# A change to a kernel

A Trainium2 kernel in raw Bass. Each change is traced through the code before it is run; then its result is given, and at the end why.

## The inputs

From the reference program:

~~~python
D_MODEL = 1024
BATCH = 1
SEQ = 1024
DEPTH = 1
HEAD_DIM = 64
SSM_WIDTH = 3 * D_MODEL // 8
FFT_WIDTH = D_MODEL // 4
ATT_WIDTH = D_MODEL - SSM_WIDTH - FFT_WIDTH
SSM_GROUP = 16
SSM_GROUPS = SSM_WIDTH // SSM_GROUP
SSM_STATE = 64
FFT_HEADS = FFT_WIDTH // HEAD_DIM
N_Q_HEADS = ATT_WIDTH // HEAD_DIM
N_KV_HEADS = 2
GQA_GROUP = N_Q_HEADS // N_KV_HEADS
KV_WIDTH = N_KV_HEADS * HEAD_DIM
IN_WIDTH = SSM_WIDTH + FFT_WIDTH + ATT_WIDTH + 2 * KV_WIDTH
WINDOW = 128
BLOCK = 128
KV_SPAN = 3 * BLOCK
D_FF = ((8 * D_MODEL // 3 + 255) // 256) * 256
DT_MIN = 1e-3
DT_MAX = 1e-1
RMS_EPS = 1e-6
NEG_INF = -1e30
PLE_DIM = 256
A_Q_HEADS = 8
A_KV_HEADS = 2
A_GROUP = A_Q_HEADS // A_KV_HEADS
A_WINDOW = 128
B_HEADS = 8
B_PATTERNS = ((128, 1), (512, 4), (2048, 16))
N_HEADS_TOTAL = A_Q_HEADS + B_HEADS
A_Q = A_Q_HEADS * HEAD_DIM
A_KV = A_KV_HEADS * HEAD_DIM
B_W = B_HEADS * HEAD_DIM
D_IN = A_Q + 2 * A_KV + 3 * B_W
D_MIX = A_Q + B_W
D_FF_2 = 2816
NUM_BUCKETS = 32
def setup_inputs(seed=0):
    out = dict(first_inputs(seed))
    for name, value in second_inputs(seed + 1).items():
        if name != "x":
            out[name + "_2"] = value
    return out
def setup_inputs(seed=0):
    import zlib
    import numpy as np
    out = dict(_drawn_inputs(seed))
    spreads = {}
    factors = {'b_ada': 2.981,
     'lam_re': 64.0,
     'log_dt': 24.352,
     'conv_b': 8.0,
     'ffn1_post_g_2': 3.534,
     'sinks_2': 8.0,
     'ffn2_pre_g_2': 3.091,
     'ffn2_post_g_2': 4.49,
     'ple_pre_g_2': 23.616,
     'lam_im': 8.0,
     'b_re': 8.0,
     'b_im': 8.0,
     'c_re': 8.0,
     'c_im': 8.0,
     'ple_post_g_2': 3.883}
    for name, (base, spread) in spreads.items():
        noise = np.random.default_rng([zlib.crc32(name.encode()), seed]).standard_normal(out[name].shape)
        drawn = base * np.exp(spread * noise) if base else spread * noise
        out[name] = __import__('jax').numpy.asarray(drawn.astype(out[name].dtype))
    for name, factor in factors.items():
        out[name] = (out[name] * factor).astype(out[name].dtype)
    return out
~~~

## The kernel

This version passes the check below. Parts that the changes do not touch are left out, as marked.

~~~python
import itertools
from contextlib import ExitStack
import concourse.bass as bass
from concourse import mybir
F32, F32R = mybir.dt.float32, mybir.dt.float32r
ACT, ALU, AX = mybir.ActivationFunctionType, mybir.AluOpType, mybir.AxisListType
P = 128
KB = 1024
SBUF0 = 16512
SEQ, D, HD = 1024, 1024, 64
KT = D // P
TT = SEQ // P
# ... lines 13 to 17 left out
CH = 8
# ... lines 19 to 21 left out
NBUF = 3
BUCKETS = 32
W_B, W_A = 1152, 384
# ... lines 25 to 36 left out
def wait(e, sem, value):
    if not isinstance(value, int) or value > 0:
        e.wait_ge(sem, value)
# ... lines 40 to 44 left out
class Chain:
    def __init__(self, e, sem, base=0, passed=None):
        self.e, self.sem, self.base, self.passed, self.n = e, sem, base, passed, 0
# ... lines 48 to 54 left out
class Tally:
    def __init__(self, e, sem):
        self.e, self.sem, self.n = e, sem, 0
# ... lines 58 to 73 left out
def build(nc, t, out, last=6):
    ctx = ExitStack()
    with ctx:
        def at(name, shape, dt, off):
            return nc.alloc_sbuf_tensor_at(name, shape, dt, offset=SBUF0 + int(off))
        sems = {}
        def S(name):
            if name not in sems:
                sems[name] = ctx.enter_context(nc.semaphore(name))
            return sems[name]
# ... lines 84 to 90 left out
        R1, R2, R3 = 88 * KB, 152 * KB, 200 * KB
# ... lines 92 to 94 left out
        vd = [dram(n, (SEQ, 640)).rearrange("(t p) n -> p t n", p=P) for n in ("vh", "vl")]
# ... lines 96 to 114 left out
        def HI(k, hf, c=slice(None)):
            return hh[hf][:, k, c]
        def LO(k, hf, c=slice(None)):
            return hl1[k // 4][:, k % 4, c] if hf else hl0[:, k, c]
# ... lines 119 to 139 left out
        class Post:
            def __init__(self, n, x, g, tmp, bias=None, y=None):
                self.rows = at(f"px{n}", [P, TT if n == 0 else 4, D], F32, x)
                self.whole = n == 0
                self.g = at(f"pg{n}", [P, D], F32, g)
                self.tmp = at(f"pt{n}", [P, D], F32, tmp)
                self.bias = None if bias is None else at(f"pb{n}", [P, D], F32, bias)
                self.y = None if y is None else at(f"py{n}", [P, D], F32, y)
# ... lines 148 to 152 left out
        PS = ctx.enter_context(nc.psum_tensor("PS", [P, 8, 512], F32))
# ... lines 154 to 164 left out
        G_OUT1 = [seg("out1", "rows", rows(t["w_out"][0]), 4) for _ in range(2)]
# ... lines 166 to 170 left out
        G_OUT2 = [seg("out2", "rows", rows(t["w_out_2"][0]), 4) for _ in range(2)]
# ... lines 172 to 174 left out
        for _ in range(2):
# ... lines 176 to 252 left out
        def rows_dma(e):
            n = 0
            for name, ap in rows_of:
                r, done = VC[name], 0
# ... lines 257 to 472 left out
        def chain_dve(e):
# ... lines 474 to 509 left out
            pr, pi = pw[:, PR:PR + CH + 1, :], pw[:, PI:PI + CH + 1, :]
# ... lines 511 to 521 left out
            e.tensor_scalar(nsk[:], sk[:], -1.0, None, ALU.mult).then_inc(S("nsk"), 1)
            e.memset(junk[:, 0:1], 0.0).then_inc(S("pw"), 1)
        def pw_dve(e, half, src):
            e.wait_ge(S("pw_t"), half + 1)
# ... lines 526 to 563 left out
        POST = [(post_m, grow[0], None, False), (post_f, grow[1], None, False),
# ... lines 565 to 572 left out
        def wait_rows(e, p, T):
            grp, k = T // 4, T % 4
            if k < 3:
                e.wait_ge(S("ng_rdy"), (p * 2 + grp) * 3 + k + 1)
            else:
                e.wait_ge(S("w_used"), NG_G[p][grp] + NG_N[p])
        def n_loads(p):
            return sum(3 if POST[q][2] is not None and POST[q][2] != "gate" else 2 for q in range(p + 1))
        def post_load_act(e, p):
            b, g, bias, _ = POST[p]
            src = t["x"][0] if p == 0 else xs
            wait(e, S("x_st0"), 64 * p)
            wait(e, S("x_st1"), 64 * p)
# ... lines 586 to 596 left out
        def post_sq_act(e, p, T):
            b, _, bias, half = POST[p]
# ... lines 599 to 609 left out
        def post_dve(e, p, T):
            b, _, bias, _ = POST[p]
# ... lines 612 to 629 left out
            e.scalar_tensor_tensor(b.tmp[:], src, stat[:, 2, T:T + 1], b.g[:], ALU.mult, ALU.mult)\
             .then_inc(S("n_tmp"), 1)
            e.wait_ge(S("n_tmp"), p * 8 + T + 1)
# ... lines 633 to 654 left out
        def norm_scale_act(e, n, T):
            e.wait_ge(S("m_r"), n * 8 + T + 1)
            e.activation(xrow(n, T), norm_row(n, T), ACT.Copy, scale=stat[:, 5, T:T + 1]).then_inc(S("m_xn"), 1)
# ... lines 658 to 670 left out
        def norm_set(e, n, q):
# ... lines 672 to 677 left out
            if n > 0 and (k == 0 or q == 1):
                e.wait_ge(S("n_tmp"), n * 8 if hf else n * 8 - 3 + q)
# ... lines 680 to 686 left out
        def first_pe(e, n, units):
            for q in range(3):
                norm_set(e, n, q)
            for h in range(2):
                for u, (ready, lhs, sem) in enumerate(units):
                    if ready is not None:
                        e.wait_ge(S("w_split"), ready + 1)
                    if n and h == 0 and u > 1:
                        e.wait_ge(S("n_tmp"), n * 8 - 3 + u)
# ... lines 696 to 701 left out
                    if h and sem is not None:
# ... lines 703 to 709 left out
        def norm_out_act(e, n, hf):
# ... lines 711 to 715 left out
            for q in range(hf * KT, hf * KT + KT):
# ... lines 717 to 719 left out
                if n > 1:
                    e.activation(HI(k, hf), src, ACT.Copy, scale=g[:, k:k + 1]).then_inc(S("ht_f"), 1)
                    continue
                wait(e, S("ht_lo"), n * 16 + q - 1)
                e.activation(fold[q % 2][:], src, ACT.Identity, scale=g[:, k:k + 1],
                             bias=0.0 if s is None else s[:, k:k + 1]).then_inc(S("ht_f"), 1)
        def norm_out_dve(e, n, hf):
            if n > 0 and hf:
                e.wait_ge(S("n_x"), n * 8)
            for q in range(hf * KT, hf * KT + KT):
                k = q % KT
                e.wait_ge(S("ht_f"), n * 16 + q + 1)
                if n > 1:
                    e.scalar_tensor_tensor(LO(k, hf), PS[:, norm_bank(q), :], NORM[n][0][:, k:k + 1], HI(k, hf).bitcast(F32),
                                           ALU.mult, ALU.subtract).then_inc(S("ht_lo"), 1)
                    continue
                e.tensor_copy(HI(k, hf), fold[q % 2][:]).then_inc(S("ht_hi"), 1)
                e.wait_ge(S("ht_hi"), n * 16 + q + 1)
                e.tensor_tensor(LO(k, hf), fold[q % 2][:], HI(k, hf).bitcast(F32), ALU.subtract).then_inc(S("ht_lo"), 1)
        def three(e, outs, a, bs, start, stop, shared=False):
            for ai, bi, first, end in ((0, 0, True, False), (0, 1, False, False), (1, 0, False, True)):
                for o, b in zip(outs, bs):
                    mm = e.matmul(o, a[ai], b[bi], start=start and first, stop=stop and end, skip_group_check=shared)
            return mm
        def rows_chunk_pe(e, g, b, lhs, free, first, end, p):
            e.wait_ge(S("w_split"), g + 1)
            wh, wl = w_view(b, "rows", "hi"), w_view(b, "rows", "lo")
            for i in range(4):
                if first and free is not None:
# ... lines 749 to 752 left out
                               first and kk == 0, end and kk == 1)
                if end and i < 3 and p is not None:
                    mm.then_inc(S("ng_rdy") if p >= 0 else S("gate_rdy"), 1)
            mm.then_inc(S("w_used"), 1)
# ... lines 757 to 763 stand in the diff
            for grp in range(2):
# ... lines 765 to 773 stand in the diff
                g0 = NG_G[p][grp]
                s0 = DN_S[p] + grp * 11
                def chunk(g, m, j0, first, end):
                    b = (s0 + j0) % 3
                    e.wait_ge(S("a_split"), s0 + 1 + m)
                    lhs = lambda kk, i: (a_hi[b][:, kk, i * P:(i + 1) * P], a_lo[b][:, kk, i * P:(i + 1) * P])
                    rows_chunk_pe(e, g, (g0 + j0) % NBUF, lhs, ("n_tmp", p * 8) if grp else ("s_ev", freed), first, end, p)
# ... lines 781 to 786 left out
        def split_a(e, p, grp, m, j0, act):
            s0 = DN_S[p] + grp * 11
            b = (s0 + j0) % 3
            src = aT[:, grp].rearrange("p (m k) n -> p m k n", k=2)[:, ds(m, 1), :, :].rearrange("p o k n -> p (o k) n")
            if act:
                g = NG_G[p][grp] + m
                wait_alone(e, S("w_used"), g - 2, S("idc"))
                e.activation(a_hi[b][:], src, ACT.Copy).then_inc(S("a_hi"), 1)
            else:
                e.wait_ge(S("a_hi"), s0 + 1 + m)
                e.tensor_tensor(a_lo[b][:], src, a_hi[b][:].bitcast(F32), ALU.subtract).then_inc(S("a_split"), 1)
# ... lines 798 to 864 left out
        def tail_dve(e, p):
# ... lines 866 to 873 left out
                norm_r_dve(e, p + 1, T)
            e.wait_ge(S("m_r"), (p + 1) * 8 + TT)
            for T in (5, 7):
                norm_scale_dve(e, p + 1, T)
# ... lines 878 to 884 stand in the diff
            for T in range(4):
                post_sq_act(e, p, T)
            for T in range(4):
                post_store_act(e, p, T)
# ... lines 889 to 901 left out
        SUMS = {0: (0, 0, 4, P, ALU.add), 3: (0, 0, 4, 0, ALU.add), 4: (4, 0, 4, P, ALU.subtract),
                5: (0, P, 4, P, ALU.add), 6: (0, P, 0, 0, ALU.subtract)}
# ... lines 904 to 906 left out
        class Slots:
            def __init__(self, f):
                b = [(G_UP[f] + i) % NBUF * 16 for i in range(3)]
                at_ = [R2 + (b[p // 4] + p % 4 * 4) * KB for p in range(7)]
                self.lo = [at(f"sl{f}{p}", [P, 4, P], F32R, o) for p, o in enumerate(at_)]
                self.sum = [at(f"ss{f}{p}", [P, 4, P], F32, o) for p, o in enumerate(at_)]
                self.hi = [at(f"sh{f}{p}", [P, 4, P], F32R, o + 2 * KB) for p, o in enumerate(at_)]
                self.raw = [at(f"sr{f}{r}", [P, KT, 256], F32, R2 + (b[2] + r * 8) * KB) for r in range(2)]
            def part(self, c, k, n):
# ... lines 916 to 920 left out
        def slot_free(e, f, c, p):
            if c == 0:
                e.wait_ge(S("w_used"), G_UP[f] + (1 if p < 4 else 2))
# ... lines 924 to 927 left out
        def quick_sp(e, f):
            w = (t["w_up"], t["ffn1_w_gu_2"], t["ffn2_w_gu_2"])[f]
            ap = cols(w)
            for c in range(SN):
                n = f * SN + c
                if c == 0:
                    e.wait_ge(S("w_used"), G_UP[f])
# ... lines 935 to 948 left out
        def turned_sums_pool(e, f):
# ... lines 950 to 952 left out
            for kh in range(2):
                hi, lo = h_part(kh, 0)
                for k in range(4):
                    e.tensor_tensor(x_raw[kh][:, k, :], hi[:, k, :].bitcast(F32), lo[:, k, :].bitcast(F32), ALU.add).then_inc(S("x_p"), 1)
# ... lines 957 to 961 left out
            for k in range(4):
                e.tensor_tensor(x_sum[1][:, k, :], x_raw[1][:, k, :], x_raw[0][:, k, :], ALU.subtract).then_inc(S("x_p"), 1)
# ... lines 964 to 966 left out
            for k in range(4):
                e.tensor_tensor(x_lo[1][:, k, :], x_sum[1][:, k, :], x_hi[1][:, k, :].bitcast(F32), ALU.subtract).then_inc(S("x_p"), 1)
# ... lines 969 to 973 left out
        def turned_sums_dve(e, f):
            n, c0, p0 = NORM_OF[f], 9 * f, XP * f
# ... lines 976 to 979 left out
            e.wait_ge(S("x_sums"), c0 + 1)
# ... lines 981 to 987 left out
            e.tensor_tensor(x_sum[2][:], x_tmp[2][:], x_t22[:], ALU.subtract).then_inc(S("x_sums"), 1)
            e.tensor_tensor(x_raw[0][:], x_raw[0][:], x_tmp[2][:], ALU.add).then_inc(S("x_sums"), 1)
            weight_sum_dve(e, f, 0, 3)
        XP = 28
        TURNED = ((0, 2), (2, 6), (4, 3), (6, 6))
        def turned_high_act(e, f, i):
            p, need = TURNED[i]
            e.wait_ge(S("x_sums"), 9 * f + need)
            if i > 1:
                e.wait_ge(S("w_used"), G_UP[f] + 2)
            src = x_sum[p] if i < 2 else x_raw[3 - i]
            e.activation(X_OF[p][0], src[:], ACT.Copy).then_inc(S("x_h"), 1)
        def turned_low_dve(e, f, i):
            p, _ = TURNED[i]
            e.wait_ge(S("x_h"), 4 * f + i + 1)
            src = x_sum[p] if i < 2 else x_raw[3 - i]
            e.tensor_tensor(X_OF[p][1], src[:], X_OF[p][0].bitcast(F32), ALU.subtract).then_inc(S("x_sums"), 1)
        def weight_sum_dve(e, f, c, p):
            k0, n0, k1, n1, op = SUMS[p]
# ... lines 1007 to 1009 left out
            e.tensor_tensor(s.sum[p][:], s.part(c, k0, n0), s.part(c, k1, n1), op).then_inc(S("s_sum"), 1)
        def weight_high(e, f, c, p):
# ... lines 1012 to 1021 left out
            else:
                e.activation(s.hi[p][:], src, ACT.Copy).then_inc(S("s_hi"), 1)
        def quick_pool(e, f):
            s = slots[f]
            for c in range(SN):
                for p in range(7):
# ... lines 1028 to 1033 left out
                    e.tensor_tensor(s.lo[p][:], src, s.hi[p][:].bitcast(F32), ALU.subtract).then_inc(S("s_op"), 1)
        def up_pe(e, f):
            g0, n = G_UP[f], NORM_OF[f]
            def part(u):
# ... lines 1038 to 1075 left out
        NORM_OF = [1, 2, 4]
# ... lines 1077 to 1097 left out
        def whole_act(e, f, i):
            o = 4 * i
            gate, val = PSr[:, o * 512:(o + 2) * 512], PSr[:, (o + 2) * 512:(o + 4) * 512]
            e.wait_ge(S("w_used"), G_UP[f] + i + 1)
# ... lines 1102 to 1111 left out
        def conv_dve(e, dst, src, i, c, done):
            e.scalar_tensor_tensor(dst[:, 1:], src[:, 0:SEQ - 1], one_of(i, 0, c), dst[:, 1:], ALU.mult, ALU.add).then_inc(S("f_tap"), 1)
            e.wait_ge(S("f_tap"), done + 1)
# ... lines 1115 to 1130 left out
        def up_act(e, f):
# ... lines 1132 to 1144 left out
            for i in range(CL, FT):
# ... lines 1146 to 1153 left out
                e.activation(s[:, 0, 0], bank(0), ACT.Copy).then_inc(S("s_ac"), 1)
                e.activation(s[:, 1, 1], bank(0), ACT.Copy).then_inc(S("s_ac"), 1)
# ... lines 1156 to 1269 left out
        ZS = [(Z1, G_Z1), (Z2, G_Z2)]
        Z_TO_DRAM = [[w for w, s in enumerate(slots) if s[1] in "qkv"] for slots, _ in ZS]
        def z_slots(z):
            slots, _ = ZS[z]
# ... lines 1274 to 1297 left out
        def z_pe(e, z):
            slots, g0 = ZS[z]
            n = 0 if z == 0 else 3
            def part(c, c0, width):
# ... lines 1302 to 1539 left out
        half = lambda ap: ap.rearrange("p (n t) -> p n t", t=CH)
# ... lines 1541 to 1573 left out
        def ssm_oo(e, ta, i):
            g0 = i * GSUB
            wait(e, S("ss_y"), i - 1)
# ... lines 1577 to 1579 left out
            for d in range(2):
# ... lines 1581 to 1589 left out
                e.tensor_tensor(o[:, 1, d], o[:, 1, d], oy[:, 1], ALU.subtract).then_inc(S("ss_oo"), 1)
        def ssm_g(e, ta, i):
            g0 = i * GSUB
            wait(e, S("ss_gp"), 2 * i)
            for d in range(2):
# ... lines 1595 to 1608 left out
                e.tensor_tensor(x[1], gy[:, 1], x[1], ALU.subtract).then_inc(S("ss_g"), 1)
# ... lines 1610 to 1633 left out
        def ssm_scan(e, ta, i):
# ... lines 1635 to 1648 left out
            wait(e, S("ss_y"), i)
# ... lines 1650 to 1654 left out
        def ssm_dve(e):
# ... lines 1656 to 1673 left out
            for q, (m, hf) in enumerate(YL_ORDER):
# ... lines 1675 to 1677 left out
                e.tensor_tensor(half(LO(m, hf)), y_half(m, hf), half(HI(m, hf).bitcast(F32)), ALU.subtract).then_inc(S("ss_yl"), 1)
# ... lines 1679 to 1681 left out
        def gated_dve(e, m):
            e.wait_ge(S("gl_s"), m + 1)
            e.tensor_tensor(half(sig[:, m, :]), half(sig[:, m, :]), yT[:, m].rearrange("p t n -> p n t"), ALU.mult).then_inc(S("gl_y"), 1)
        def gated_low_pool(e, q):
            m, hf = q // 2, q % 2
            e.wait_ge(S("gl_h"), q + 1)
            e.tensor_tensor(LO(m, hf), sig[:, m, hf * 512:hf * 512 + 512], HI(m, hf).bitcast(F32), ALU.subtract).then_inc(S("gl_l"), 1)
        def gated_act(e, q):
            m, hf = q // 2, q % 2
            e.wait_ge(S("gl_y"), m + 1)
            e.activation(HI(m, hf), sig[:, m, hf * 512:hf * 512 + 512], ACT.Copy).then_inc(S("gl_h"), 1)
        def ssm_pe(e):
            def kernel_(i):
                g0 = i * GSUB
                e.wait_ge(S("ss_oo"), 4 * i + 4)
                wait(e, S("ss_kc"), i)
# ... lines 1698 to 1705 left out
            def states(i):
                g0 = i * GSUB
                e.wait_ge(S("ss_g"), 4 * i + 4)
                wait(e, S("ss_d"), i)
# ... lines 1710 to 1719 left out
            def output(i):
# ... lines 1721 to 1723 left out
                wait(e, S("ss_gl"), i)
# ... lines 1725 to 1749 left out
            for m in range(3):
# ... lines 1751 to 1762 left out
                mm.then_inc(S("w_used") if m == 2 else S("gl_mm"), 1)
# ... lines 1764 to 1768 left out
        def ssm_act(e):
            def kernel_(i):
                e.wait_ge(S("ss_k"), i + 1)
                wait(e, S("kd"), 16 * i)
                e.activation(ksb[:, :, 0:240], PS[0:GC, 1:3, :].rearrange("p b (g n) -> p (b g) n", n=256)[:, :, 0:240],
                             ACT.Copy).then_inc(S("ss_kc"), 1)
# ... lines 1775 to 1779 left out
            def output(i):
                e.wait_ge(S("ss_y"), i + 1)
                wait(e, S("yd_st"), 16 * (i - 1))
# ... lines 1783 to 1794 left out
            for m, hf in YH_ORDER:
# ... lines 1796 to 1799 left out
                e.activation(half(HI(m, hf)), y_half(m, hf), ACT.Copy).then_inc(S("ss_yh"), 1)
# ... lines 1801 to 1803 left out
            for m in range(3):
                if m == 2:
                    e.wait_ge(S("w_used"), G_GLU + 1)
                else:
                    e.wait_ge(S("gl_mm"), m + 1)
                e.activation(sig[:, m, :], PSr[:, (m + 1) * SEQ:(m + 2) * SEQ], ACT.Sigmoid).then_inc(S("gl_s"), 1)
                if m == 0:
                    prep_act_end(e)
        def ssm_sp(e):
            def kernel_(i):
# ... lines 1814 to 1817 left out
                wait(e, S("ss_y"), i - 1)
# ... lines 1819 to 1827 left out
                    e.dma_start(yT[r:r + GC, g // 8], yd.rearrange("(t c) g n -> g c t n", c=GC)[g]).then_inc(S(f"row_ld{g // 8}"), 16)
            kernel_(0)
            for i in range(TURNS):
                if i + 1 < TURNS:
# ... lines 1832 to 1839 stand in the diff
            def __init__(self, name, z, heads, h0, ch0, width):
                self.name, self.z, self.heads, self.h0, self.ch0 = name, z, heads, h0, ch0
                self.n = len(heads) * TT
                self.q0, self.k0, self.v0 = (144, 64, 64) if z else (0, 0, 0)
                self.qs = 512 if width <= 512 else 1024
                self.units, self.chunks = [], []
                for m in range(self.n):
                    k0, k1 = heads[m // TT].keys(m % TT)
                    q = []
                    for c in range(k0, k1, 4):
                        q.append((len(self.chunks) + len(q), c, min(c + 4, k1)))
                    self.units.append((heads[m // TT], m % TT, k0, k1, q))
                    self.chunks += q
            def unit_end(self, m):
                return self.ch0 + (self.units[m][4][-1][0] + 1 if m >= 0 else 0)
            def group(self, g):
                us = self.units[4 * g:4 * g + 4]
                return us, min(u[2] for u in us), max(u[3] for u in us)
            def last_unit(self, key, ver):
                return max(i for i, h in enumerate(self.heads) if (h.k_ver if key == "k" else h.v_ver) == ver) * TT + TT
# ... lines 1860 to 1887 stand in the diff
        TURN_BANK = (4, 5, 7)
        oh_b = at("oh_b", [BUCKETS + 1, W_B], F32, 80 * KB + 512)
        oh_a = at("oh_a", [BUCKETS + 1, W_A], F32, 85 * KB)
        relb = at("relb", [BUCKETS, 16], F32, 86 * KB + 512)
        relb1 = at("relb1", [BUCKETS + 1, 16], F32, 87 * KB)
        tst = [at("tst_a", [16, W_A], F32, 74 * KB + 512), at("tst_b", [16, W_B], F32, 76 * KB)]
        PIECES = [(0, 0, W_A)] + [(1, c, min(c + 512, W_B)) for c in range(0, W_B, 512)]
        def tab_pe(e, q):
            k, c, c1 = PIECES[q]
            if q == 0:
                e.wait_ge(S("rb"), 2)
            wait(e, S("tb_ev"), q - 1)
            e.matmul(PS[0:16, 2 + q % 2, 0:c1 - c], relb1[:], (oh_b if k else oh_a)[:, c:c1], start=True, stop=True)\
             .then_inc(S("tb_mm"), 1)
        def tab_act(e, q):
            k, c, c1 = PIECES[q]
            e.wait_ge(S("tb_mm"), q + 1)
            e.activation(tst[k][:, c:c1], PS[0:16, 2 + q % 2, 0:c1 - c], ACT.Copy, scale=8.0).then_inc(S("tb_ev"), 1)
# ... lines 1906 to 1920 left out
        def att_load_q(e, s, a, h):
            d = s.heads[h]
            sem = S(f"at_q{h % 2}")
            if h >= 2:
                e.wait_ge(S("at_s"), s.h0 * TT + (h - 1) * TT)
            for i in range(2):
                e.dma_start(a.q2[h % 2][i * HD:(i + 1) * HD, :].bitcast(F32), qkd[i][d.q_row:d.q_row + HD, :]).then_inc(sem, 16)
            if s is att_bi:
                tab = t["bias1"][d.tab]
            else:
                tab = bass.AP(tensor=tabd.tensor, offset=127 + d.tab * P * W_B, ap=[[W_B - 1, P], [1, d.width]])
            e.dma_start(a.tab[h % 2][:, 0:d.width], tab).then_inc(sem, 16)
        def att_load_k(e, s, a, h):
            d = s.heads[h]
            if h and s.heads[h - 1].k_ver == d.k_ver:
                return
            if d.k_ver >= 2:
                e.wait_ge(S("at_s"), s.h0 * TT + s.last_unit("k", d.k_ver - 2))
            for i in range(2):
                for r in range(2):
                    e.dma_start(a.kk[d.k_ver % 2][i][r * HD:(r + 1) * HD, :].bitcast(F32), qkd[i][d.k_row:d.k_row + HD, :])\
# ... lines 1942 to 1956 stand in the diff
            if s.z == 0:
                e.wait_ge(S("ss_y"), TURNS)
                e.wait_ge(S("ad_mm"), 32)
                for h in range(2):
# ... lines 1961 to 1966 stand in the diff
                e.dma_start(oh_a[:], t["oh_a"]).then_inc(S("oh_ld"), 16)
                e.dma_start(relb[:], t["rel_bias_2"]).then_inc(S("oh_ld"), 16)
                for h in range(2, len(s.heads)):
                    att_load_k(e, s, a, h)
                    att_load_q(e, s, a, h)
                    att_load_v(e, s, a, h)
                return
            for h in range(2, len(s.heads)):
                att_load_k(e, s, a, h)
                att_load_q(e, s, a, h)
                att_load_v(e, s, a, h)
        def att_first_sp(e, s, a):
# ... lines 1979 to 1981 left out
            for q in (q0, q0 + 4):
                e.wait_ge(S(f"z_st{q % 2}"), 32 * (q // 2 + 1))
            att_load_k(e, s, a, 0)
            att_load_q(e, s, a, 0)
# ... lines 1986 to 1991 stand in the diff
            if b == 0:
                e.wait_ge(S(f"at_q{h % 2}"), s.q0 + 48 * (h // 2 + 1))
                e.wait_ge(S(f"at_k{d.k_ver % 2}"), s.k0 + 64 * (d.k_ver // 2 + 1))
            wait(e, S("at_s"), n + m - 1)
            for c in range(k0 * P, k1 * P, 512):
                c1 = min(c + 512, k1 * P)
                o = m % 2 * s.qs + c - k0 * P
                for i, kk in enumerate(a.kk[d.k_ver % 2]):
                    mm = e.matmul(PSr[:, o:o + c1 - c], a.q2[h % 2][:, b * P:(b + 1) * P], kk[:, c:c1],
                                  start=i == 0, stop=i == 1)
            mm.then_inc(S("at_qk"), 1)
        def att_pe(e, s, a):
            n, g_ = s.h0 * TT, s.h0 * 2
            def turn_p(m):
                d, b, k0, k1, chunks = s.units[m]
                e.wait_ge(S("at_dg"), n + m + 1)
                for q, c0, c1 in chunks:
                    if q >= 3:
                        e.wait_ge(S("at_lo"), s.ch0 + q - 2)
                    elif q == 2 and s is att_bi:
                        e.wait_ge(S("gl_s"), 3)
                    for k in range(c0, c1):
# ... lines 2014 to 2035 stand in the diff
                scores(e, s, a, 1)
                scores(e, s, a, 2)
            else:
                e.wait_ge(S("gl_s"), 1)
# ... lines 2040 to 2063 stand in the diff
             .then_inc(S("at_exp"), 1)
        def att_act(e, s, a):
            n, g_ = s.h0 * TT, s.h0 * 2
# ... lines 2067 to 2084 stand in the diff
            for par in range(2):
                e.wait_ge(S(f"z_st{par}"), z_stores(s.z, par))
            for m in range(s.n):
                g = m // 4
# ... lines 2089 to 2101 stand in the diff
            def score(m):
                d, b, k0, k1, _ = s.units[m]
                w, r, j0 = (k1 - k0) * P, m % 8, (k0 - b) * P + d.off
                if m >= 4:
                    e.wait_ge(S("at_tr"), s.unit_end(m - 4))
# ... lines 2107 to 2113 stand in the diff
            def low_(m):
                _, b, _, _, chunks = s.units[m]
                _, kb0, _ = s.group(m // 4)
# ... lines 2117 to 2133 stand in the diff
            if s is att_bi:
                gated_dve(e, 0)
                gated_dve(e, 1)
            score(2)
            for m in range(s.n):
                if m + 1 < s.n:
# ... lines 2140 to 2174 stand in the diff
        p_hi = at("p_hi", [P, 2, SEQ], F32R, 44 * KB)
        p_lo = at("p_lo", [P, 2, SEQ], F32R, 52 * KB)
        def ple_sp(e):
            e.wait_ge(S("a_split"), DN_S[4] + 11)
            e.dma_start(p_nat[:], t["p_2"][0, 0].rearrange("(t p) n -> p t n", p=P)).then_inc(S("oh_ld"), 16)
        def ple_turned_act(e):
            e.wait_ge(S("pl_t"), 1)
            e.activation(p_hi[:].rearrange("p k n -> p (k n)"), PSr[:, 2048:4096], ACT.Copy).then_inc(S("pl_hi"), 1)
        def ple_turned_dve(e):
            e.wait_ge(S("pl_hi"), 1)
            e.tensor_tensor(p_lo[:].rearrange("p k n -> p (k n)"), PSr[:, 2048:4096],
                            p_hi[:].rearrange("p k n -> p (k n)").bitcast(F32), ALU.subtract).then_inc(S("pl_lo"), 1)
        def ple_pe(e):
            norm_half_pe(e, 5, 0)
            e.wait_ge(S("ht_lo"), 16 * 5 + 8)
            p_tiles = lambda grp: lambda kk, i: tuple(v[:, kk, (grp * 4 + i) * P:(grp * 4 + i + 1) * P] for v in (p_hi, p_lo))
            def gate_tiles(m, tiles):
# ... lines 2192 to 2195 left out
                for i in tiles:
                    if m == 0:
                        e.wait_ge(S("n_tmp"), 37 + i)
# ... lines 2199 to 2202 left out
                if tiles[-1] == 3:
                    mm.then_inc(S("w_used"), 1)
            gate_tiles(0, (0, 1))
            e.wait_ge(S("oh_ld"), 64)
            e.wait_ge(S("n_tmp"), 40)
# ... lines 2208 to 2225 left out
        def ple_act(e):
            for grp in range(2):
                for k in range(4):
                    if k < 3:
                        e.wait_ge(S("gate_rdy"), grp * 3 + k + 1)
                    else:
                        e.wait_ge(S("w_used"), G_PLE[grp] + 4)
                    if grp:
                        e.wait_ge(S("n_y"), 8 + k + 1)
                    e.activation(gs[:, k, :], ys(k), ACT.Sigmoid).then_inc(S("gs"), 1)
                if grp == 0:
                    norm_out_act(e, 5, 1)
                    post_load_act(e, 5)
                for k in range(4):
                    post_sq_act(e, 5, grp * 4 + k)
                    post_store_act(e, 5, grp * 4 + k)
        def ple_dve(e):
            norm_out_dve(e, 5, 1)
            for T in range(TT):
                post_dve(e, 5, T)
        with nc.Block() as block:
            @block.sync
            def _(e):
                prep_sp(e)
                stream_load(e, NBUF, G_DFT)
                u_load_sp(e)
# ... lines 2252 to 2258 stand in the diff
                quick_sp(e, 1)
                stream_load(e, G_UP[1] + CL + 2, G_Z2 + 9)
# ... lines 2261 to 2267 stand in the diff
                ple_sp(e)
                stream_load(e, G_DN[2][1] + NBUF, g_end)
                for h in range(2):
                    e.wait_ge(S(f"x_st{h}"), 64 * last)
            @block.gpsimd
            def _(e):
                prep_pool(e)
                stream_split(e, 0, G_OUT1[0] + 2)
                ada_late_pool(e)
                att_pool(e, att_bi, mem_bi)
                stream_split(e, G_OUT1[0] + 2, G_UP[0] + CL)
# ... lines 2279 to 2283 left out
                stream_split(e, G_UP[1] + CL, G_OUT2[0] + 2)
                att_pool(e, att_ab, mem_ab)
                stream_split(e, G_OUT2[0] + 2, G_UP[2] + CL)
# ... lines 2287 to 2290 left out
            def _(e):
# ... lines 2292 to 2307 left out
            def _(e):
# ... lines 2309 to 2334 left out
            def _(e):
# ... lines 2336 to 2400 left out
~~~

## The check

Each version is built for the chip and then run in the instruction-level simulator with its race detector on. The run must end, and the outputs must be finite and agree with the reference within bounds. A version can fail by a data race, a semaphore race, a deadlock, NaN or inf, wrong values, a read of memory that it has not written, or a refusal by the build. The simulator fills memory that was never written with NaN and refuses most reads of bytes that still belong to an earlier tile.

## Change 1, to the kernel above

~~~diff
--- before.py
+++ after.py
@@ -757,7 +757,7 @@
         def from_tiles(k0, grp):
             return lambda kk, i: tile_of(k0 + kk, grp * 4 + i)
         def out_pe(e, p):
-            done = 12 if p == 0 else 44
+            done = 6 if p == 0 else 22
             if p == 0:
                 e.wait_ge(S("gl_l"), 6)
                 e.wait_ge(S("gl_h"), 6)
@@ -765,9 +765,9 @@
                 for m in range(4):
                     g = NG_G[p][grp] + m
                     if m in (0, 3):
-                        e.wait_ge(S("at_yl"), done - 4 if m == 0 and grp == 0 else done - 1 + grp)
+                        e.wait_ge(S("at_yl"), done - 2 if m == 0 and grp == 0 else done - 1 + grp)
                     rows_chunk_pe(e, g, g % NBUF, from_tiles(2 * m, grp),
-                                  ("n_tmp", p * 8) if grp else ("at_yl", [done - 4, done - 4, done - 4, done]),
+                                  ("n_tmp", p * 8) if grp else ("at_ad", [2 * done - 1, 2 * done - 1, 2 * done - 1, 2 * done]),
                                   m == 0, m == 3, p)
         def down_pe(e, p):
             for grp in range(2):
@@ -878,7 +878,7 @@
             if p < 4:
                 norm_out_dve(e, p + 1, 1)
         def out_act(e, p):
-            e.wait_ge(S("at_yl"), 12 if p == 0 else 44)
+            e.wait_ge(S("at_yl"), 6 if p == 0 else 22)
             if p == 0:
                 e.wait_ge(S("tb_row"), 32)
             post_load_act(e, p)
@@ -1832,8 +1832,8 @@
                     kernel_(i + 1)
                 output(i)
         class Head:
-            def __init__(self, q_row, k_row, k_ver, v_cols, v_ver, slot, half, tab, off, width, keys, sink):
-                self.q_row, self.k_row, self.k_ver, self.v_cols, self.v_ver = q_row, k_row, k_ver, v_cols, v_ver
+            def __init__(self, q_row, k_row, k_ver, v_col, v_ver, slot, half, tab, off, width, keys, sink):
+                self.q_row, self.k_row, self.k_ver, self.v_col, self.v_ver = q_row, k_row, k_ver, v_col, v_ver
                 self.slot, self.half, self.tab, self.off, self.width = slot, half, tab, off, width
                 self.keys, self.sink = keys, sink
         class Att:
@@ -1860,28 +1860,30 @@
         near2 = lambda b: (max(b - 1, 0), min(b + 2, TT))
         near1 = lambda b: (max(b - 1, 0), b + 1)
         causal = lambda b: (0, b + 1)
-        att_bi = Att("bi", 0, [Head(h * HD, 384 + h // 3 * HD, h // 3, (h // 3 * HD,) * 2, h // 3, 5 + h // 2, h % 2, h, P, 3 * P, near2, h)
+        att_bi = Att("bi", 0, [Head(h * HD, 384 + h // 3 * HD, h // 3, h // 3 * HD, h // 3 * 2 + h % 2, 5 + h // 2, h % 2, h, P, 3 * P, near2, h)
                                for h in range(6)], 0, 0, 384)
-        att_ab = Att("ab", 1, [Head(h * HD, 512 + h // 4 * HD, h // 4, (h // 4 * HD,) * 2, h // 4, h // 2, h % 2, h, P, 2 * P, near1, 6 + h)
+        att_ab = Att("ab", 1, [Head(h * HD, 512 + h // 4 * HD, h // 4, h // 4 * HD, h // 4 * 2 + h % 2, h // 2, h % 2, h, P, 2 * P, near1, 6 + h)
                                for h in range(8)] +
-                     [Head(640 + h * HD, 1152 + h * HD, 2 + h, (P + h // 2 * P,), 2 + h // 2, 4 + h // 2, h % 2, 8 + h,
+                     [Head(640 + h * HD, 1152 + h * HD, 2 + h, P + h * HD, 4 + h, 4 + h // 2, h % 2, 8 + h,
                            896, SEQ, causal, None) for h in range(8)], 6, len(att_bi.chunks), 1024)
         class AttMem:
-            def __init__(self, s, ph, pl, kbs, q2, kh, kl, tab, v, pr):
+            def __init__(self, s, kbs, ph, pl, q2, kh, kl, tab, v, pr, dg):
                 w, w1 = (1024, 1024) if s.qs == 1024 else (384, 385)
-                scr = R2 + ((G_OUT2 if s.z else G_OUT1)[0] + 2) % NBUF * 16 * KB
-                self.ph = at(f"ph_{s.name}", [P, kbs, 512], F32R, ph)
-                self.pl = at(f"pl_{s.name}", [P, kbs, 512], F32R, pl)
+                self.ph = [at(f"ph_{s.name}{i}", [P, n, 512], F32R, o) for i, (n, o) in enumerate(zip(kbs, ph))]
+                self.pl = [at(f"pl_{s.name}{i}", [P, n, 512], F32R, o) for i, (n, o) in enumerate(zip(kbs, pl))]
                 self.q2 = [at(f"q2_{s.name}{i}", [P, SEQ], F32R, o) for i, o in enumerate(q2)]
                 self.kk = [[at(f"{n}_{s.name}{i}", [P, SEQ], F32R, o) for n, o in (("k2h", kh[i]), ("k2l", kl[i]))] for i in range(2)]
                 self.tab = [at(f"tab_{s.name}{i}", [P, w], F32, o) for i, o in enumerate(tab)]
-                self.v = [[at(f"{n}_{s.name}{i}", [P, TT, P], F32R, o + k * 4 * KB) for k, n in enumerate(("vvh", "vvl"))]
-                          for i, o in enumerate(v)]
-                self.pr = [at(f"pr_{s.name}{i}", [P, w1], F32, o) for i, o in enumerate((*pr, scr, scr + 4 * KB))]
-                self.dg = [at(f"dg_{s.name}{i}", [P, P], F32, scr + 8 * KB + i * 512) for i in range(2)]
+                self.v = [at(f"vv_{s.name}{i}", [P, TT, P], F32R, o) for i, o in enumerate(v)]
+                self.pr = [at(f"pr_{s.name}{i}", [P, w1], F32, o) for i, o in enumerate(pr)]
+                self.dg = [at(f"dg_{s.name}{i}", [P, P], F32, o) for i, o in enumerate(dg)]
+                self.t = [at(f"t_{s.name}{i}", [P, 512], F32, R3 + i * 2 * KB) for i in range(2)]
         k_ = lambda *v: [int(x * KB) for x in v]
-        mem_bi = AttMem(att_bi, 44 * KB, 0, 5, k_(24, 28), k_(32, 18), k_(36, 40), k_(67.5, 69), k_(10, 54), k_(64, 65.75))
-        mem_ab = AttMem(att_ab, 0, 16 * KB, 8, k_(32, 36), k_(40, 44), k_(48, 52), k_(56, 60), k_(64, 72), k_(80, 84))
+        scr = [R2 // KB + (g[0] + 2) % NBUF * 16 for g in (G_OUT1, G_OUT2)]
+        mem_bi = AttMem(att_bi, (5, 5), k_(44, 54), k_(0, scr[0] + 4.5), k_(24, 28), k_(32, 18), k_(36, 40), k_(67.5, 69), k_(10, 14),
+                        k_(64, 65.75, scr[0], scr[0] + 1.75), k_(scr[0] + 3.5, scr[0] + 4))
+        mem_ab = AttMem(att_ab, (4, 8), k_(0, 8), k_(24, 32), k_(48, 52), k_(56, 60), k_(64, 68), k_(72, 76), k_(80, 84),
+                        k_(*(scr[1] + 4 * i for i in range(4))), (R3 + 6816, R3 + 4608))
         sk = at("sk", [P, 14], F32, R3 + 7328)
         ast = at("ast", [P, 3, 8], F32, R3 + 7392)
         NM, DEN, RD = range(3)
@@ -1942,15 +1944,14 @@
                      .then_inc(S(f"at_k{d.k_ver % 2}"), 16)
         def att_load_v(e, s, a, h):
             d = s.heads[h]
-            if h and s.heads[h - 1].v_ver == d.v_ver:
+            if d.v_ver in [s.heads[k].v_ver for k in range(h)]:
                 return
             if d.v_ver >= 2:
                 e.wait_ge(S("at_pv"), s.h0 * 2 + s.last_unit("v", d.v_ver - 2) // 4)
-            w = P // len(d.v_cols)
             for i in range(2):
-                for r, c in enumerate(d.v_cols):
-                    e.dma_start(a.v[d.v_ver % 2][i][:, :, r * w:(r + 1) * w].bitcast(F32), vd[i][:, :, c:c + w])\
-                     .then_inc(S(f"at_v{d.v_ver % 2}"), 16)
+                r = (d.half + i) % 2 * HD
+                e.dma_start(a.v[d.v_ver % 2][:, :, r:r + HD].bitcast(F32), vd[i][:, :, d.v_col:d.v_col + HD])\
+                 .then_inc(S(f"at_v{d.v_ver % 2}"), 16)
         def att_sp(e, s, a):
             for par in range(2):
                 e.wait_ge(S(f"z_st{par}"), z_stores(s.z, par))
@@ -1961,6 +1962,7 @@
                     att_load_k(e, s, a, 0) if h == 0 else None
                     att_load_q(e, s, a, h)
                 att_load_v(e, s, a, 0)
+                att_load_v(e, s, a, 1)
                 e.wait_ge(S("gl_l"), 6)
                 e.wait_ge(S("gl_h"), 6)
                 e.dma_start(oh_b[:], t["oh_b"]).then_inc(S("oh_ld"), 16)
@@ -1986,6 +1988,7 @@
             att_load_q(e, s, a, 1)
             e.wait_ge(S(f"z_st{(q0 + 5) % 2}"), 32 * ((q0 + 5) // 2 + 1))
             att_load_v(e, s, a, 0)
+            att_load_v(e, s, a, 1)
         def scores(e, s, a, m):
             d, b, k0, k1, _ = s.units[m]
             h, n = m // TT, s.h0 * TT
@@ -2014,22 +2017,22 @@
                         mm = e.matmul(PS[:, TURN_BANK[q % 3], (k - c0) * P:(k - c0 + 1) * P],
                                       a.pr[m % 4][:, (k - k0) * P:(k - k0 + 1) * P], a.dg[m % 2][:], start=True, stop=True)
                     mm.then_inc(S("at_tr"), 1)
-            def values(g):
+            def values(g, part, parts):
                 us, kb0, kb1 = s.group(g)
                 d = us[0][0]
-                e.wait_ge(S("at_lo"), s.unit_end(4 * g + 3))
-                e.wait_ge(S(f"at_v{d.v_ver % 2}"), s.v0 + 32 * (d.v_ver // 2 + 2))
-                wait(e, S("at_yl"), g_ + g)
-                if s is att_bi and g == 0:
-                    e.wait_ge(S("gl_s"), 3)
-                vh, vl = a.v[d.v_ver % 2]
-                todo = [(v, x, k) for v, x in ((vh, a.ph), (vh, a.pl), (vl, a.ph)) for k in range(kb0, kb1)]
-                for i, (v, x, k) in enumerate(todo):
+                if part == 0:
+                    e.wait_ge(S("at_lo"), s.unit_end(4 * g + 3))
+                    e.wait_ge(S(f"at_v{d.v_ver % 2}"), s.v0 + 32 * (d.v_ver // 2 + 1))
+                    wait(e, S("at_ad"), g_ + g)
+                todo = [(x, k) for k in range(kb0, kb1) for x in (a.ph[g % 2], a.pl[g % 2])]
+                for i in range(part * len(todo) // parts, (part + 1) * len(todo) // parts):
+                    x, k = todo[i]
                     bs = [u[1] % 4 for u in us if u[2] <= k < u[3]]
                     c = slice(bs[0] * P, bs[-1] * P + P)
-                    mm = e.matmul(PS[:, 6, c], v[:, k, :], x[:, k - kb0, c], start=i == 0, stop=i == len(todo) - 1,
+                    mm = e.matmul(PS[:, 6, c], a.v[d.v_ver % 2][:, k, :], x[:, k - kb0, c], start=i == 0, stop=i == len(todo) - 1,
                                   skip_group_check=True)
-                mm.then_inc(S("at_pv"), 1)
+                if part == parts - 1:
+                    mm.then_inc(S("at_pv"), 1)
             if s is att_ab:
                 z_all_freed(e, 1)
                 scores(e, s, a, 0)
@@ -2040,24 +2043,19 @@
                 scores(e, s, a, 2)
                 e.wait_ge(S("gl_s"), 2)
             for m in range(s.n):
-                if m % 4 or m == 0:
-                    turn_p(m)
-                if m + 3 < s.n and (m % 4 or m == 0):
+                if m + 3 < s.n:
                     scores(e, s, a, m + 3)
-                if m % 4 == 3:
-                    if m + 1 < s.n:
-                        turn_p(m + 1)
-                    if m + 4 < s.n:
-                        scores(e, s, a, m + 4)
-                    values(m // 4)
+                turn_p(m)
+                if m > 4 and m % 4:
+                    values(m // 4 - 1, m % 4 - 1, 3)
                 if s is att_bi and 12 <= m < 12 + len(PIECES):
                     tab_pe(e, m - 12)
+            values(s.n // 4 - 1, 0, 1)
         def exps(e, s, a, m):
             d, _, k0, k1, _ = s.units[m]
             w, r, n = (k1 - k0) * P, m % 8, s.h0 * TT
             e.wait_ge(S("at_s"), n + m + 1)
             if d.sink is not None:
-                e.wait_ge(S("at_sk"), n + m + 1)
                 w += 1
             x = a.pr[m % 4][:, 0:w]
             e.activation(x, x, ACT.Exp, scale=-1.0, bias=ast[:, NM, r:r + 1], accum_out=ast[:, DEN, r:r + 1])\
@@ -2067,18 +2065,23 @@
             def high(m):
                 _, b, _, _, chunks = s.units[m]
                 _, kb0, _ = s.group(m // 4)
-                if m % 4 == 0:
-                    wait(e, S("at_pv"), g_ + m // 4)
+                if m % 4 == 0 and m >= 8:
+                    e.wait_ge(S("at_pv"), g_ + m // 4 - 1)
                 for q, c0, c1 in chunks:
                     e.wait_ge(S("at_tr"), s.ch0 + q + 1)
-                    e.activation(a.ph[:, c0 - kb0:c1 - kb0, b % 4 * P:(b % 4 + 1) * P],
+                    e.activation(a.ph[m // 4 % 2][:, c0 - kb0:c1 - kb0, b % 4 * P:(b % 4 + 1) * P],
                                  PS[:, TURN_BANK[q % 3], 0:(c1 - c0) * P].rearrange("p (k n) -> p k n", n=P), ACT.Copy)\
                      .then_inc(S("at_hi"), 1)
+            def y_part(g):
+                d = s.units[4 * g][0]
+                e.wait_ge(S("at_pv"), g_ + g + 1)
+                wait(e, S("at_yl"), s.h0 + (g // 4 - 1) * 2 + g % 2 + 1 if g >= 4 else 0)
+                r, o = (slice(h * HD, (h + 1) * HD) for h in (d.half, 1 - d.half))
+                e.activation(a.t[g % 2][r], PS[o, 6, :], ACT.Copy).then_inc(S("at_yp"), 1)
             def y_high(g):
                 d = s.units[4 * g][0]
-                e.wait_ge(S("at_pv"), g_ + g + 1)
-                r = slice(d.half * HD, (d.half + 1) * HD)
-                e.activation(HI(d.slot, g % 2)[r], PS[r, 6, :], ACT.Copy).then_inc(S("at_yh"), 1)
+                e.wait_ge(S("at_ad"), g_ + g + 1)
+                e.activation(HI(d.slot, g % 2), a.t[g % 2][:], ACT.Copy).then_inc(S("at_yh"), 1)
             if s is att_ab:
                 exps(e, s, a, 0)
                 exps(e, s, a, 1)
@@ -2089,13 +2092,17 @@
                 if m + 2 < s.n:
                     exps(e, s, a, m + 2)
                 high(m)
+                if m % 4 == 0 and m >= 8:
+                    y_part(g - 2)
                 if s is att_bi and 1 <= m < 7:
                     gated_act(e, m - 1)
-                if m % 4 == 1 and g:
-                    y_high(g - 1)
+                if m % 4 == 1 and m >= 8 and (g - 2) % 4 >= 2:
+                    y_high(g - 2)
                 if s is att_bi and 12 <= m < 12 + len(PIECES):
                     tab_act(e, m - 12)
-            y_high(s.n // 4 - 1)
+            for g in range(s.n // 4 - 2, s.n // 4):
+                y_part(g)
+                y_high(g)
         def att_dve(e, s, a):
             n, g_ = s.h0 * TT, s.h0 * 2
             e.wait_ge(S("sk_ld"), 32)
@@ -2107,7 +2114,10 @@
                 if b == 0:
                     e.wait_ge(S(f"at_q{m // TT % 2}"), s.q0 + 48 * (m // TT // 2 + 1))
                 e.wait_ge(S("at_qk"), n + m + 1)
-                low = 3e30 if d.sink is None else nsk[:, d.sink:d.sink + 1]
+                low = 3e30
+                if d.sink is not None:
+                    low = nsk[:, d.sink:d.sink + 1]
+                    e.tensor_copy(a.pr[m % 4][:, w:w + 1], low)
                 e.tensor_tensor_reduce(out=a.pr[m % 4][:, 0:w], in0=PSr[:, m % 2 * s.qs:m % 2 * s.qs + w],
                                        in1=a.tab[m // TT % 2][:, j0:j0 + w], scale=-0.125, scalar=low, op0=ALU.add,
                                        op1=ALU.min, accum_out=ast[:, NM, r:r + 1]).then_inc(S("at_s"), 1)
@@ -2117,17 +2127,16 @@
                 for q, c0, c1 in chunks:
                     e.wait_ge(S("at_hi"), s.ch0 + q + 1)
                     o = (slice(None), slice(c0 - kb0, c1 - kb0), slice(b % 4 * P, (b % 4 + 1) * P))
-                    e.tensor_tensor(a.pl[o], PS[:, TURN_BANK[q % 3], 0:(c1 - c0) * P].rearrange("p (k n) -> p k n", n=P),
-                                    a.ph[o].bitcast(F32), ALU.subtract).then_inc(S("at_lo"), 1)
+                    e.tensor_tensor(a.pl[m // 4 % 2][o], PS[:, TURN_BANK[q % 3], 0:(c1 - c0) * P].rearrange("p (k n) -> p k n", n=P),
+                                    a.ph[m // 4 % 2][o].bitcast(F32), ALU.subtract).then_inc(S("at_lo"), 1)
             def share(m):
                 e.wait_ge(S("at_exp"), n + m + 1)
                 e.reciprocal(ast[:, RD, m % 8:m % 8 + 1], ast[:, DEN, m % 8:m % 8 + 1]).then_inc(S("at_rd"), 1)
-            def y_low(g):
+            def y_sum(g):
                 d = s.units[4 * g][0]
-                e.wait_ge(S("at_yh"), g_ + g + 1)
+                e.wait_ge(S("at_yp"), g_ + g + 1)
                 r = slice(d.half * HD, (d.half + 1) * HD)
-                e.tensor_tensor(LO(d.slot, g % 2)[r], PS[r, 6, :], HI(d.slot, g % 2)[r].bitcast(F32), ALU.subtract)\
-                 .then_inc(S("at_yl"), 1)
+                e.tensor_tensor(a.t[g % 2][r], PS[r, 6, :], a.t[g % 2][r], ALU.add).then_inc(S("at_ad"), 1)
             score(0)
             score(1)
             share(0)
@@ -2140,35 +2149,36 @@
                     share(m + 1)
                 if m + 3 < s.n:
                     score(m + 3)
-                if m % 4 == 2 and m > 2:
-                    y_low(m // 4 - 1)
                 low_(m)
+                if m % 4 == 0 and m >= 8:
+                    y_sum(m // 4 - 2)
                 if s is att_bi and m == 0:
                     gated_dve(e, 2)
                 if s is att_bi and m == 10:
                     tab_dve(e)
-            y_low(s.n // 4 - 1)
+            y_sum(s.n // 4 - 2)
+            y_sum(s.n // 4 - 1)
         def att_pool(e, s, a):
             n = s.h0 * TT
-            def sink_column(m):
-                d, _, k0, k1, _ = s.units[m]
-                if d.sink is not None:
-                    e.wait_ge(S("at_s"), n + m + 1)
-                    e.tensor_copy(a.pr[m % 4][:, (k1 - k0) * P:(k1 - k0) * P + 1], nsk[:, d.sink:d.sink + 1]).then_inc(S("at_sk"), 1)
+            def y_low(g):
+                d = s.units[4 * g][0]
+                e.wait_ge(S("at_yh"), s.h0 + g // 4 * 2 + g % 2 + 1)
+                e.tensor_tensor(LO(d.slot, g % 2), a.t[g % 2][:], HI(d.slot, g % 2).bitcast(F32), ALU.subtract).then_inc(S("at_yl"), 1)
             def diagonal(m):
                 e.wait_ge(S("at_rd"), n + m + 1)
                 if m >= 2:
                     e.wait_ge(S("at_tr"), s.unit_end(m - 2))
                 e.tensor_scalar(a.dg[m % 2][:], ident[:], ast[:, RD, m % 8:m % 8 + 1], None, ALU.mult).then_inc(S("at_dg"), 1)
-            sink_column(0)
-            sink_column(1)
-            e.wait_ge(S("w_used"), (G_OUT2 if s.z else G_OUT1)[0])
+            if s is att_bi:
+                e.wait_ge(S("w_used"), G_OUT1[0])
             for m in range(s.n):
                 diagonal(m)
-                if m + 2 < s.n:
-                    sink_column(m + 2)
-                if s is att_bi and 1 <= m < 7:
-                    gated_low_pool(e, m - 1)
+                if s is att_bi and 2 <= m < 8:
+                    gated_low_pool(e, m - 2)
+                if m % 4 == 3 and m >= 8 and (m // 4 - 2) % 4 >= 2:
+                    y_low(m // 4 - 2)
+            y_low(s.n // 4 - 2)
+            y_low(s.n // 4 - 1)
         nsk = at("nsk", [P, 14], F32, R3 + 6720)
         gs = at("gs", [P, 4, D], F32, 0)
         p_nat = at("p_nat", [P, TT, 256], F32, 16 * KB)
@@ -2252,7 +2262,7 @@
                 stream_load(e, G_DFT, G_OUT1[0] + 2)
                 ssm_sp(e)
                 att_sp(e, att_bi, mem_bi)
-                e.wait_ge(S("at_yl"), 12)
+                e.wait_ge(S("at_yl"), 6)
                 stream_load(e, G_OUT1[0] + 2, G_UP[0] + CL)
                 quick_sp(e, 0)
                 stream_load(e, G_UP[0] + CL + 2, G_UP[1] + CL)
@@ -2261,7 +2271,7 @@
                 att_first_sp(e, att_ab, mem_ab)
                 stream_load(e, G_Z2 + 9, G_OUT2[0] + 2)
                 att_sp(e, att_ab, mem_ab)
-                e.wait_ge(S("at_yl"), 44)
+                e.wait_ge(S("at_yl"), 22)
                 stream_load(e, G_OUT2[0] + 2, G_UP[2] + CL)
                 quick_sp(e, 2)
                 stream_load(e, G_UP[2] + CL + 2, G_DN[2][1] + NBUF)
~~~

### Trace

1. Hunks in order.
- `out_pe`: `done` becomes 6/22; the `at_yl` thresholds change; the bank-free wait moves to `at_ad`.
- `out_act`: the `at_yl` wait becomes 6/22.
- `Head` and the head lists: one `v_col`, new `v_ver` numbering.
- `AttMem`: `ph` and `pl` doubled, one `v` tile per slot, new `t` at `R3`, new offsets, `pr` and `dg` placed per set.
- `att_load_v`: high and low halves side by side, 2 DMAs per version; `att_sp` and `att_first_sp` also load head 1.
- `values`: split in three parts, waits `at_ad`, new `at_v` count; the PE loop is reordered.
- `exps`: the `at_sk` wait is removed.
- ACT: `high` is double-buffered, `y_part` is new, `y_high` reads `t`.
- DVE: sink `tensor_copy` added in `score`; `y_sum` replaces `y_low`.
- Pool: `sink_column` removed, `y_low` added, the `w_used` wait kept for `att_bi` only, `gated_low_pool` one trip later.
- SP: the `at_yl` waits become 6/22.

2. `at_v` counts. In `att_bi`, `v_ver` for h = 0..5 is 0,1,0,3,2,3. Each version adds 32. The wait `s.v0 + 32 * (d.v_ver // 2 + 1)` gives 32, 32, 64, 64. Both semaphores end at 64, which equals `v0` = 64 for `att_ab`. There the versions are 0,1,0,1,2,3,2,3,4..11, six per parity. In `att_bi`, version 3 is loaded at h = 3 after `at_pv >= last_unit("v",1)//4` = 16//4 = 4, and version 2 at h = 4 after 24//4 = 6. A reload therefore follows the `values` that waited for the earlier count, so the counts cannot mix.

3. `values` parts. At m = 5,6,7 group 0 runs parts 0,1,2, and the last group runs after the loop. Part 0 waits `at_lo >= unit_end(4g+3)`, and `turn_p(4g+3)` stands earlier on PE. `ph[0]` has 4 blocks in `att_ab`. Even groups have b = 0..3 and keys 0..4, so 4 blocks suffice; `near2` needs 5 and has 5. `high(m)` at m = 8 overwrites `ph[0]` after `at_pv >= g_ + 1`, and `pl` follows through `at_hi`. Both overwrites are ordered.

4. Bank 6 and `t`. `values(g)` waits `at_ad >= g_ + g`, which is `y_sum(g-1)`. That waited `at_yp`, so both readers of the bank are finished. `y_part` reads `PS[o]` before `y_sum` reads `PS[r]`, with no overlap in time. `t[0]` takes g = 0 (half 0) and g = 2 (half 1); `y_high(2)` waits `at_ad >= g_ + 3` and then reads all 128 partitions, both halves written. `y_part(4)` waits `at_yl >= h0 + 1`, which is `y_low(2)`. `at_yh` and `at_yl` rise for g%4 in {2,3}: 6 in `att_bi`, 16 more in `att_ab`, total 22, matching the new constants. `y_sum` has one PSUM input and one SBUF input. `y_part` moves 64 partitions from `o` to `r`; the Trainium skill does not say whether ScalarE accepts that shift.

5. Deadlock? Middle trip: ACT `y_part(0)` at m = 8 needs `values(0)` part 2 (PE m = 7). DVE `y_sum(0)` comes after `low_(8)`, and PE needs it at m = 9. PE `scores(m+3)` waits `at_s >= n+m+2`, which is `score(m+1)`, issued at DVE trip m-2. Pool `y_low(2)` at m = 19 needs `y_high(2)` at ACT m = 17. ACT `y_part(4)` at m = 24 finds it done. At the tail, `y_part(10)` needs `y_low(7)`-level count 0+2+0+1 = 3, which is `y_low(6)` at Pool m = 35. No cycle appears.

6. The added sink copy and its neighbours. In `score`: `e.tensor_copy(a.pr[m % 4][:, w:w + 1], low)` carries no `then_inc`. The next DVE instruction writes `a.pr[m % 4][:, 0:w]` and increments `at_s`. For m = 0 of `att_bi`, w = 256: the copy writes column 256 and the reduce columns 0..255, which are disjoint. The earlier reader of the slot, `turn_p(m-4)`, is covered by the `at_tr` wait in front. `exps` then does `wait_ge(S("at_s"), n + m + 1)`, `w += 1`, and reads and rewrites columns 0..256 on ACT. The old order came from `at_sk`, incremented on the copy itself; that wait is gone.

7. Does `at_s` cover the copy? The increment is attached to the reduce, not to the copy. The Trainium skill, "PSUM — Partial Sum Buffer", calls the VectorE queue strict FIFO and says engine-attached updates fire on completion of that instruction; it states completion in program order for matmuls. The Trainium skill, "VectorE: DVE Perf Modes", says an instruction that is not held starts before earlier Vector instructions have finished, and that the drain is no visibility fence. For m = 0 of `att_bi` the reduce reads PSUM bank `PSr[...]` and `tab` from partition 0 and writes partition 0, like the copy, so nothing in the held model forces it to wait. For m = 0 no wait and no further DVE instruction stands between the copy and the `at_s` increment that ACT uses. No semaphore therefore names the copy's completion, and the ACT read of column w is unordered with that write.

8. The copy's input. `nsk` was written on DVE with `then_inc(S("nsk"), 1)`; the reduce already used it as a scalar, and any wait on `nsk` lies in left-out lines.

9. `scores(m+3)` before `turn_p(m)`: it overwrites the score slot of m+1 after `at_s >= n+m+2`. With `qs` = 1024 the slots are banks 0-3, apart from `TURN_BANK` and bank 6. Closed by that wait.

10. Placement. `mem_ab`: ph 0-24, pl 24-48, q2 48-56, kh 56-64, kl 64-72, tab 72-80, v 80-88 KiB, disjoint and below `R1`. `t` covers R3..R3+4096; `dg` covers R3+4608..5120 and R3+6816..7328, between `nsk` (ends 6776) and `sk` (7328). `mem_bi` scratch: pr at +0 and +1.75 KiB of 1540 bytes each, dg +3.5..4.5, `pl[1]` +4.5..14.5, inside 16 KiB. `ph[1]` at 54-64 ends at `pr[0]`. What earlier phases keep at R3..R3+5120 and R3+6816 is defined in left-out lines.

11. Dropped Pool wait in `att_ab`. It guarded `dg` in the weight buffer; `dg` has moved to R3. Now `pr[0]` and `pr[1]` sit in that buffer, written by `score(0)` and `score(1)` after `at_qk`, which follows `z_all_freed` on PE. The splitter's use of that buffer is in left-out lines.

12. `out_pe`. For p = 0, m = 0, grp 0 waits `at_yl >= 4`, covering slots 5 and 6; m = 3 waits 5 then 6, covering slot 7 by half. For p = 3, 20 covers slots 0..6. `at_ad` ends at 12 and 44, equal to `2 * done`. SP reloads the scratch buffer after `at_yl >= 6`, which follows every `values` and `y_sum`.

13. Weighing. Counts, banks, sizes and wait cycles close. The open place is step 7: the sink copy into `pr[m % 4][:, w]` reaches `exps` only through an increment on a different instruction, from unit 0 of `att_bi` onward. A checker that credits in-order retirement on VectorE would accept it, and the partition shift in `y_part` is a smaller build risk. The forecast is a data race between that copy and the `Exp` activation.

Verdict before the run: it fails with a data race (chance of passing: 42 in 100).

### Result

The version passed the check. It also gave the right result on a Trainium2 chip.

## Why change 1 passed

A near version failed with a data race:

~~~text
RaceCondition: Serialization hazard (Pool instruction with Q7 core 4 reading SBUF partitions 64-79 then Pool instruction with Q7 core 0 reading SBUF partitions 64-79): the earlier instruction is Pool instruction #133 and engine Pool is only synchronized with Pool instructions through #131 when the current instruction issues; two Q7 cores both reading, or both writing, the same 16 SBUF partitions at the same time can corrupt data and hang the Pool engine (seen on trn2 hardware). Make the Pool engine wait for the earlier instruction's completion before it issues the current one.
Earlier instruction:
[cut]
~~~

From that version to this one (the hunks that bear on the fault; 6 others are left out):

~~~diff
--- before.py
+++ after.py
@@ -1877,12 +1877,12 @@
                 self.v = [at(f"vv_{s.name}{i}", [P, TT, P], F32R, o) for i, o in enumerate(v)]
                 self.pr = [at(f"pr_{s.name}{i}", [P, w1], F32, o) for i, o in enumerate(pr)]
-                self.dg = [at(f"dg_{s.name}{i}", [P, P], F32, dg + i * 512) for i in range(2)]
-                self.t = at(f"t_{s.name}", [P, 512], F32, t)
+                self.dg = [at(f"dg_{s.name}{i}", [P, P], F32, o) for i, o in enumerate(dg)]
+                self.t = [at(f"t_{s.name}{i}", [P, 512], F32, R3 + i * 2 * KB) for i in range(2)]
         k_ = lambda *v: [int(x * KB) for x in v]
         scr = [R2 // KB + (g[0] + 2) % NBUF * 16 for g in (G_OUT1, G_OUT2)]
         mem_bi = AttMem(att_bi, (5, 5), k_(44, 54), k_(0, scr[0] + 4.5), k_(24, 28), k_(32, 18), k_(36, 40), k_(67.5, 69), k_(10, 14),
-                        k_(64, 65.75, scr[0], scr[0] + 1.75), R3, R3 + KB)
+                        k_(64, 65.75, scr[0], scr[0] + 1.75), k_(scr[0] + 3.5, scr[0] + 4))
         mem_ab = AttMem(att_ab, (4, 8), k_(0, 8), k_(24, 32), k_(48, 52), k_(56, 60), k_(64, 68), k_(72, 76), k_(80, 84),
-                        k_(*(scr[1] + 4 * i for i in range(4))), R3, R3 + KB)
+                        k_(*(scr[1] + 4 * i for i in range(4))), (R3 + 6816, R3 + 4608))
         sk = at("sk", [P, 14], F32, R3 + 7328)
         ast = at("ast", [P, 3, 8], F32, R3 + 7392)
@@ -2076,12 +2076,11 @@
                 d = s.units[4 * g][0]
                 e.wait_ge(S("at_pv"), g_ + g + 1)
-                wait(e, S("at_yl"), g_ + g)
+                wait(e, S("at_yl"), s.h0 + (g // 4 - 1) * 2 + g % 2 + 1 if g >= 4 else 0)
                 r, o = (slice(h * HD, (h + 1) * HD) for h in (d.half, 1 - d.half))
-                e.activation(a.t[r], PS[o, 6, :], ACT.Copy).then_inc(S("at_yp"), 1)
+                e.activation(a.t[g % 2][r], PS[o, 6, :], ACT.Copy).then_inc(S("at_yp"), 1)
             def y_high(g):
                 d = s.units[4 * g][0]
                 e.wait_ge(S("at_ad"), g_ + g + 1)
-                r = slice(d.half * HD, (d.half + 1) * HD)
-                e.activation(HI(d.slot, g % 2)[r], a.t[r], ACT.Copy).then_inc(S("at_yh"), 1)
+                e.activation(HI(d.slot, g % 2), a.t[g % 2][:], ACT.Copy).then_inc(S("at_yh"), 1)
             if s is att_ab:
                 exps(e, s, a, 0)
@@ -2098,5 +2097,5 @@
                 if s is att_bi and 1 <= m < 7:
                     gated_act(e, m - 1)
-                if m % 4 == 1 and m >= 8:
+                if m % 4 == 1 and m >= 8 and (g - 2) % 4 >= 2:
                     y_high(g - 2)
                 if s is att_bi and 12 <= m < 12 + len(PIECES):
@@ -2138,5 +2137,5 @@
                 e.wait_ge(S("at_yp"), g_ + g + 1)
                 r = slice(d.half * HD, (d.half + 1) * HD)
-                e.tensor_tensor(a.t[r], PS[r, 6, :], a.t[r], ALU.add).then_inc(S("at_ad"), 1)
+                e.tensor_tensor(a.t[g % 2][r], PS[r, 6, :], a.t[g % 2][r], ALU.add).then_inc(S("at_ad"), 1)
             score(0)
             score(1)
@@ -2164,7 +2163,6 @@
             def y_low(g):
                 d = s.units[4 * g][0]
-                e.wait_ge(S("at_yh"), s.h0 * 2 + g + 1)
-                r = slice(d.half * HD, (d.half + 1) * HD)
-                e.tensor_tensor(LO(d.slot, g % 2)[r], a.t[r], HI(d.slot, g % 2)[r].bitcast(F32), ALU.subtract).then_inc(S("at_yl"), 1)
+                e.wait_ge(S("at_yh"), s.h0 + g // 4 * 2 + g % 2 + 1)
+                e.tensor_tensor(LO(d.slot, g % 2), a.t[g % 2][:], HI(d.slot, g % 2).bitcast(F32), ALU.subtract).then_inc(S("at_yl"), 1)
             def diagonal(m):
                 e.wait_ge(S("at_rd"), n + m + 1)
@@ -2172,9 +2170,11 @@
                     e.wait_ge(S("at_tr"), s.unit_end(m - 2))
                 e.tensor_scalar(a.dg[m % 2][:], ident[:], ast[:, RD, m % 8:m % 8 + 1], None, ALU.mult).then_inc(S("at_dg"), 1)
+            if s is att_bi:
+                e.wait_ge(S("w_used"), G_OUT1[0])
             for m in range(s.n):
                 diagonal(m)
                 if s is att_bi and 2 <= m < 8:
                     gated_low_pool(e, m - 2)
-                if m % 4 == 3 and m >= 8:
+                if m % 4 == 3 and m >= 8 and (m // 4 - 2) % 4 >= 2:
                     y_low(m // 4 - 2)
             y_low(s.n // 4 - 2)
~~~

The weakest place is `y_low`, which this change moves from VectorE to Pool. It reads `a.t[g % 2][:]` and the whole of `HI(d.slot, g % 2)`: 128 partitions from partition 0, like `diagonal` beside it. Each Q7 core stays on the same 16 partitions in both instructions.

The near version sliced these operands with `[r]`. For `d.half` = 1 they start at partition 64, and Q7 cores count from the operand's start partition, so core 0 reads 64-79. Its only wait was `at_yh`, which does not cover the Pool instruction in front. The message states the rule: two cores reading the same 16 partitions at once can corrupt data and hang Pool. The pair is likely `diagonal(19)` (core 4) and `y_low(2)` (core 0), the first group with half 1. The original kernel had the same slice on VectorE, where no Q7 cores are involved.

The full-height read needs both halves written. Two `t` tiles collect them (g = 0 and g = 2 fill `t[0]`), and `(m // 4 - 2) % 4 >= 2` runs `y_low` only after the second.

The sink `tensor_copy` reaches `exps` through `at_s`, incremented by the reduce behind it on the VectorE queue. The detector accepted that, and the chip run gave the right result.

The trace in hindsight. Step 7 went wrong: "No semaphore therefore names the copy's completion, and the ACT read of column w is unordered with that write." It assumed that a reduce which may start early can also signal before the copy has landed. The Trainium skill, "VectorE: DVE Perf Modes", speaks there of early starts and same-engine reads, not of a later instruction finishing first; the skill gives the queue as strict FIFO and states no completion order for it. Step 13 named in-order retirement yet weighed against it.

No step checked the start partitions of the new Pool `y_low` against `diagonal`, the place where the near version failed.

In step 5, "`y_low(7)`-level" is a mislabel; count 3 is `y_low(6)` at m = 35, as the step goes on to say. The other counts hold on recount.

To carry over. When a partition-sliced operation moves to Pool, compare its operands' start partitions with those of neighbouring Pool instructions: a different start can put another Q7 core on the same 16 partitions, and where both cores read, or both write, them, the pair needs a wait or an explicit drain on Pool between them, or full-height operands. A VectorE write without an increment was accepted here when its reader on another engine waited on the next VectorE instruction's increment.
